# A change to a kernel

A Trainium2 kernel in Tile. Each change is traced through the code before it is run; then its result is given, and at the end why.

## The inputs

From the reference program:

~~~python
D_MODEL = 1024
BATCH = 1
SEQ = 256
DEPTH = 2
MEM_LEN = 256
GRID_W = 64
CHUNK = 128
Q_BLOCK = 128
EPS = 1e-6
GM_GROUPS = 4
GM_GROUP_DIM = 128
GM_WIDTH = GM_GROUPS * GM_GROUP_DIM
HEAD_DIM = 64
N_Q_HEADS = 8
N_KV_HEADS = 2
Q_PER_KV = N_Q_HEADS // N_KV_HEADS
ATT_WIDTH = N_Q_HEADS * HEAD_DIM
KV_WIDTH = N_KV_HEADS * HEAD_DIM
ROPE_THETA = 10000.0
MIX_WIDTH = GM_WIDTH + ATT_WIDTH
IN_WIDTH = 2 * GM_WIDTH + ATT_WIDTH + 2 * KV_WIDTH
SPLITS = (GM_WIDTH, 2 * GM_WIDTH, 2 * GM_WIDTH + ATT_WIDTH, 2 * GM_WIDTH + ATT_WIDTH + KV_WIDTH)
X_HEADS = 4
X_HEAD_DIM = D_MODEL // X_HEADS
N_EXPERTS = 16
EC_FACTOR = 2
EXPERT_FF = 1024
RWKV_HEADS = 8
RWKV_HEAD_DIM = 64
RWKV_DIM = RWKV_HEADS * RWKV_HEAD_DIM
DECAY_LORA = 64
ICLR_LORA = 64
GATE_LORA = 128
LNX_EPS = 64e-5
MLA_HEADS = 8
QK_NOPE_DIM = 64
QK_ROPE_DIM = 32
V_HEAD_DIM = 64
Q_LORA_RANK = 256
KV_LORA_RANK = 128
NEG_INF = -1e30
FFN_DIM = 2816
CONV_WIDTH = 3
NORM_EPS = 1e-6
MAX_POS_OFFSET = 1024
def setup_inputs(seed=0):
    out = dict(first_inputs(seed))
    for name, value in second_inputs(seed + 1).items():
        if name != "x":
            out[name + "_2"] = value
    return out
def setup_inputs(seed=0):
    import zlib
    import numpy as np
    out = dict(_drawn_inputs(seed))
    spreads = {}
    factors = {'xattn_norm_g': 4.088,
     'attn_norm_2': 2.767,
     'iclr_base_2': 2.971,
     'lnx_w_2': 6.483,
     'lnx_b_2': 6.608,
     'q_norm_2': 8.0,
     'kv_norm_2': 7.12,
     'conv_b_2': 3.676,
     'final_norm_2': 7.883,
     'ffn_norm_2': 2.969}
    for name, (base, spread) in spreads.items():
        noise = np.random.default_rng([zlib.crc32(name.encode()), seed]).standard_normal(out[name].shape)
        drawn = base * np.exp(spread * noise) if base else spread * noise
        out[name] = jnp.asarray(drawn.astype(out[name].dtype))
    for name, factor in factors.items():
        out[name] = (out[name] * factor).astype(out[name].dtype)
    return out
~~~

## The kernel

This version passes the check below. Parts that the changes do not touch are left out, as marked.

~~~python
import math
from contextlib import ExitStack, contextmanager
from types import SimpleNamespace
import numpy as np
import concourse.bass as bass
import concourse.tile as tile
from concourse import mybir
from concourse._compat import with_exitstack
F32 = mybir.dt.float32
F32R = mybir.dt.float32r
I32 = mybir.dt.int32
AF = mybir.ActivationFunctionType
ALU = mybir.AluOpType
AX = mybir.AxisListType
PSUM = bass.MemoryType.PSUM
P = 128
T = 256
NT = T // P
NTT = NT
D = 1024
KD = D // P
EPS = 1e-6
FIRST = dict(bufs={"1": 5, "2": 4, "4": 14, "u4": 6, "k4": 7}, slot=1024, ring={"": 7, "k": 3},
             spl={"": 3, "k": 3}, psum={"": 4, "u": 2, "k": 2})
EARLY = [("", 10), ("/", 3), ("k/", 3)]
EXPERT_SLOTS = [("*", 7), ("k*", 3), ("u", 6), ("k", 7)]
SECOND = dict(bufs={"1": 3, "2": 7, "4": 15, "m0": 2, "m1": 3, "m2": 4, "m4": 4, "g4": 4}, slot=1024,
              ring={"": 4, "g": 4}, spl={"": 4, "g": 4}, psum={"": 4, "m": 2, "g": 2})
C = 32
SPLIT = 512
DEC = math.exp(-0.5)
def const_tables():
    f = np.float32
    p = np.arange(P)
    both = {"ident": np.eye(P, dtype=f)}
    one, two = {}, {}
    one["rsel"] = (p[:, None] % 32 == np.arange(16)[None, :]).astype(f)
    one["iota"] = np.tile(np.arange(1, 33, dtype=f), (P, 1))
    n_pairs = 16
    rows = T // 64
    row_id = np.repeat(np.arange(rows, dtype=f), 64)
    col_id = np.tile(np.arange(64, dtype=f), rows)
    freqs = np.exp(f(-math.log(10000.0)) * np.arange(n_pairs, dtype=f) / f(n_pairs)).astype(f)
    ang = np.concatenate([row_id[:, None] * freqs, col_id[:, None] * freqs], axis=-1).astype(f)
    cs, sn = np.cos(ang).astype(f), np.sin(ang).astype(f)
    c2 = np.repeat(cs, 2, axis=1)
    s2 = np.stack([-sn, sn], axis=-1).reshape(T, 64)
    one["ropeC"] = c2.reshape(NT, P, 64).transpose(1, 0, 2).reshape(P, NT * 64)
    one["ropeS"] = s2.reshape(NT, P, 64).transpose(1, 0, 2).reshape(P, NT * 64)
    two["ones"] = np.ones((P, P), f)
    two["ones64"] = (p[:, None] // 64 == p[None, :] // 64).astype(f)
    two["strict"] = (p[:, None] < p[None, :]).astype(f)
    two["below"] = (p[:, None] // C > p[None, :] // C).astype(f)
    two["incl"] = (p[:, None] <= p[None, :]).astype(f)
    two["causal"] = np.where(p[None, :] <= p[:, None], 0.0, -1e30).astype(f)
# ... lines 56 to 65 left out
    both["invf"] = np.tile(inv, (P, 1))
    unit = (2 * np.arange(16)[None, :, None] + (p // 64)[:, None, None]
            == np.arange(C)[None, None, :]).astype(f).reshape(P, 16 * C)
    tables, off = [], {}
    for i, parts in enumerate((both, one, two)):
        at = 0
# ... lines 72 to 76 left out
CST, CST_OFF, LOADED = const_tables()
COLS = [
    ("mix_norm_g", 8), ("xattn_norm_g", 8), ("ffn_norm_g", 8), ("branch_norm_g", 8), ("gm_b_s", 4),
    ("attn_norm_2", 8), ("ffn_norm_2", 8), ("mu_shift_2", 14), ("decay_base_2", 4), ("iclr_base_2", 4),
    ("k_k_2", 4), ("k_a_2", 4), ("r_k_2", 4), ("lnx_w_2", 4), ("lnx_b_2", 4), ("q_norm_2", 2),
    ("kv_norm_2", 1), ("conv_w_2", 66), ("conv_b_2", 22),
]
COL_OFF = {}
# ... lines 85 to 91 left out
NCOLS = _at + 16
ROWS = [("q_g", 64), ("q_s", 64), ("k_g", 64), ("k_s", 64), ("v_g", 512)]
ROW_OFF = {}
# ... lines 95 to 99 left out
NROWS = _at // 2
def lay_out(x):
# ... lines 102 to 127 left out
    return out
class Pair:
    def __init__(self, body, kt):
        self.p = [[body.sb([P, min(4, kt - k), T], "a", F32R) for k in range(0, kt, 4)] for _ in range(2)]
    def hi(self, k, n=1, s=slice(0, T)):
        v = self.p[0][k // 4][:, k % 4:k % 4 + n, s]
        return v[:, 0] if n == 1 else v
    def lo(self, k, n=1, s=slice(0, T)):
        v = self.p[1][k // 4][:, k % 4:k % 4 + n, s]
        return v[:, 0] if n == 1 else v
class Body:
    def __init__(self, tc, I, ctx):
        self.tc, self.nc, self.I = tc, tc.nc, I
        self.keep = ctx.enter_context(tc.tile_pool(name="keep", bufs=1))
        self.dram = ctx.enter_context(tc.tile_pool(name="dram", bufs=1, space=bass.MemoryType.DRAM))
        self.n = 0
        self.banks = []
        self.cst_t = {}
        self.fam = ""
        self.loads = 0
    def nm(self, s="t"):
        self.n += 1
        return f"{s}_{self.n}"
    def ps(self, *shape):
        fam = self.of(self.cfg["psum"])
        t = self.psp.tile([P, 512], F32, tag="ps" + fam, name=self.nm("ps"), bufs=self.cfg["psum"][fam])
        if not shape:
            return t
        n = 1
        for s in shape:
            n *= s
        v = t[:, :n]
        if len(shape) == 2:
            v = v.rearrange("p (a b) -> p a b", b=shape[1])
        elif len(shape) == 3:
            v = v.rearrange("p (a b c) -> p a b c", b=shape[1], c=shape[2])
        return v
    def phase(self, cfg):
        es = ExitStack()
        pool = lambda name, **k: es.enter_context(self.tc.tile_pool(name=self.nm(name), bufs=1, **k))
        self.psp = pool("psp", space=PSUM)
        self.wk = pool("wk", reuse_waits="tile")
        self.cfg = cfg
        return es
    def of(self, counts):
        return self.fam if self.fam in counts else ""
    @contextmanager
    def family(self, fam):
        old, self.fam = self.fam, fam
        yield
        self.fam = old
    def sb(self, shape, tag, dt=F32, bufs=None):
        n = 1
        for s in shape[1:]:
            n *= s
        kb = next(c for c in (0.25, 1, 2, 4) if n * 4 <= c * 1024)
        bufs = self.cfg["bufs"]
        key = f"{self.fam}{kb:.0f}"
        key = key if key in bufs else f"{max(kb, 1):.0f}"
        t = self.wk.tile([P, max(64, int(key[-1]) * 256)], dt, tag="c" + key, name=self.nm(tag), bufs=bufs[key])
        v = t[:shape[0], :n]
        if len(shape) == 2:
            return v
        names = "abcd"[:len(shape) - 1]
        return v.rearrange(f"p ({' '.join(names)}) -> p {' '.join(names)}",
                           **{c: w for c, w in zip(names[1:], shape[2:])})
    def tiny(self, shape, dt=F32, tag="tiny", bufs=9):
        n = 1
        for s in shape[1:]:
            n *= s
        assert n <= 32
        t = self.wk.tile([P, 32], dt, tag=self.fam + tag + str(dt), name=self.nm(tag), bufs=bufs)
        v = t[:shape[0], :n]
        if len(shape) == 3:
            v = v.rearrange("p (a b) -> p a b", b=shape[2])
        return v
    def cst(self, name):
        i, o, w = CST_OFF[name]
        return self.cst_t[i][:, o:o + w]
    def load_cst(self, pool, i):
        self.cst_t[i] = pool.tile([P, CST[i].shape[1]], F32, name=f"cst{i}")
        self.nc.scalar.dma_start(self.cst_t[i], self.I[f"cst{i}"])
    def col(self, name, l, i=0, w=1):
        o = COL_OFF[name, l] if l is not None else COL_OFF[name]
        return self.cols_t[:, o + i:o + i + w]
    def row(self, name, l):
        w = dict(ROWS)[name]
        o = ROW_OFF[name, 0]
        return self.rows_t[:, o:o + w]
    def bcast_dma(self, dst, src):
        n = src.shape[-1]
        self.nc.sync.dma_start(dst, bass.AP(tensor=src.tensor, offset=src.offset, ap=[[0, P], [1, n]]))
    def mm(self, out, lhsT, rhs, start=True, stop=True, **k):
        self.nc.tensor.matmul(out, lhsT, rhs, start=start, stop=stop, skip_group_check=True, **k)
    def tr(self, out, in_):
        n = in_.shape[0]
        self.nc.tensor.transpose(out, in_, self.cst("ident")[:n, :n])
    def rsqrt(self, out, s, tmp):
        v = self.nc.vector
        t = tmp()
        v.tensor_scalar(out.bitcast(I32), s.bitcast(I32), -0.5, float(0x5F3759DF), op0=ALU.mult, op1=ALU.add)
        for _ in range(3):
            v.scalar_tensor_tensor(t, out, -0.5, out, op0=ALU.mult, op1=ALU.mult)
            v.tensor_tensor(t, t, s, op=ALU.mult)
            v.scalar_tensor_tensor(out, t, 1.5, out, op0=ALU.add, op1=ALU.mult)
    def rstd_cols(self, ss, width, eps=EPS):
        v = self.nc.vector
        s, m, r, t = (self.tiny([P, NT]) for _ in range(4))
        v.tensor_scalar(s, ss, 1.0 / width, eps, op0=ALU.mult, op1=ALU.add)
        v.tensor_scalar(m, ss, -0.5 / width, -0.5 * eps, op0=ALU.mult, op1=ALU.add)
        v.tensor_scalar(r.bitcast(I32), s.bitcast(I32), -0.5, float(0x5F3759DF), op0=ALU.mult, op1=ALU.add)
        for _ in range(3):
            for c in (slice(c, c + 1) for c in range(NT)):
                v.scalar_tensor_tensor(t[:, c], r[:, c], m[:, c], r[:, c], op0=ALU.mult, op1=ALU.mult)
            for c in (slice(c, c + 1) for c in range(NT)):
                v.scalar_tensor_tensor(r[:, c], t[:, c], 1.5, r[:, c], op0=ALU.add, op1=ALU.mult)
        return r
    def wload(self, view, src, name="w"):
        fam = self.of(self.cfg["ring"])
        t = self.wk.tile([P, self.cfg["slot"]], F32, tag="w" + fam, name=self.nm(name), bufs=self.cfg["ring"][fam])
        t = view(t)
        self.nc.sync.dma_start(t, src)
        return t
    def wchunk(self, w, k0, kn, n0, nn, name="w"):
        src = w[k0 * P:(k0 + kn) * P, n0:n0 + nn].rearrange("(k p) n -> p k n", p=P)
        return self.wload(lambda t: t[:, :kn * nn].rearrange("p (k n) -> p k n", n=nn), src, name)
    def chunks(self, K, nn):
        step = min(K, self.cfg["slot"] // nn)
        return [(k, min(step, K - k)) for k in range(0, K, step)]
    def feat(self, act, w, k0, K, n0, nt, outs=None):
        outs = outs or self.feat_banks(nt)
        for k, kn in self.chunks(K, nt * P):
            wt = self.wchunk(w, k0 + k, kn, n0, nt * P)
            self.gemm_feat(act, k, wt, kn, 0, nt, outs, k == 0, k + kn == K)
        return outs
    def tok(self, act, w, k0, K, n0, nn, outs=None, start=True, stop=True, ak0=0):
        outs = outs or [self.ps(nn) for _ in range(NT)]
        for k, kn in self.chunks(K, nn):
            wt = self.wchunk(w, k0 + k, kn, n0, nn)
            self.gemm_tok(act, ak0 + k, wt, kn, 0, nn, outs, start and k == 0, stop and k + kn == K)
        return outs
    def part(self, c, dt=F32R):
        fam = self.of(self.cfg["spl"])
        return self.wk.tile([P, SPLIT], dt, tag="s" + c + fam, name=self.nm("w" + c), bufs=self.cfg["spl"][fam])
    def split(self, w, shape):
        n = 1
        for s in shape:
            n *= s
        vw = lambda t: t[:, :n] if len(shape) == 1 else t[:, :n].rearrange("p (a b) -> p a b", b=shape[1])
        h, lo = (vw(self.part(c)) for c in "hl")
        self.nc.scalar.activation(h, w, AF.Copy)
        self.nc.vector.tensor_tensor(lo, w, h.bitcast(F32), op=ALU.subtract)
        return h, lo
    def act_pair(self, kt):
        return Pair(self, kt)
    def mm3(self, out, a, b, start, stop):
        self.mm(out, a[0], b[0], start, False)
        self.mm(out, a[1], b[0], False, False)
        self.mm(out, a[0], b[1], False, stop)
    def gemm_tok(self, act, ak0, w, kn, n0, nn, outs, start=True, stop=True):
        step = max(1, SPLIT // nn)
        for k in range(0, kn, step):
            kk = min(step, kn - k)
            h, lo = self.split(w[:, k:k + kk, n0:n0 + nn], [kk, nn])
            for j in range(kk):
                for t in range(NT):
                    s = slice(t * P, (t + 1) * P)
                    a = (act.hi(ak0 + k + j, 1, s), act.lo(ak0 + k + j, 1, s))
                    self.mm3(outs[t], a, (h[:, j], lo[:, j]), start and k + j == 0, stop and k + j == kn - 1)
    def gemm_feat(self, act, ak0, w, kn, n0, nt, outs, start=True, stop=True):
        nn = nt * P
        step = max(1, SPLIT // nn)
        for k in range(0, kn, step):
            kk = min(step, kn - k)
            h, lo = self.split(w[:, k:k + kk, n0:n0 + nn], [kk, nn])
            for j in range(kk):
                b = (act.hi(ak0 + k + j), act.lo(ak0 + k + j))
                for f in range(nt):
                    s = slice(f * P, (f + 1) * P)
                    first = start and k + j == 0 and f % 2 == 0
                    self.mm3(outs[f], (h[:, j, s], lo[:, j, s]), b, first, stop and k + j == kn - 1)
    def feat_banks(self, nt):
        out = []
        for f in range(0, nt, 2):
            b = self.ps(2, T)
            pair = [b[:, 0], b[:, 1]]
            out += pair
            self.banks.append((pair[0], b))
        return out[:nt]
    def rstd_tok(self, x, width, eps=EPS):
        nc = self.nc
        ss = self.tiny([P, NT])
        for t in range(NT):
            j = self.sb([P, D], "junk")
            if t % 2 == 0:
                nc.scalar.activation(j[:, :width], x[t], AF.Square, accum_out=ss[:, t:t + 1])
            else:
                nc.vector.scalar_tensor_tensor(j[:, :width], x[t], 1.0, x[t], op0=ALU.mult, op1=ALU.mult,
                                               accum_out=ss[:, t:t + 1])
        nc.vector.tensor_scalar(ss, ss, 1.0 / width, eps, op0=ALU.mult, op1=ALU.add)
        r = self.tiny([P, NT])
        self.rsqrt(r, ss, lambda: self.tiny([P, NT]))
        return r
    def scaled(self, x, r, width=D):
        xs = []
        for t in range(NT):
            xs.append(self.sb([P, width], f"xs{width}"))
            self.nc.vector.tensor_scalar(xs[t], x[t], r[:, t:t + 1], None, op0=ALU.mult)
        return xs
    def evac_pair(self, dst, k, src, g=None, n=1, s=slice(0, T)):
        nc = self.nc
        h, lo = dst.hi(k, n, s), dst.lo(k, n, s)
        if g is None:
            nc.scalar.activation(h, src, AF.Copy)
            nc.vector.tensor_tensor(lo, src, h.bitcast(F32), op=ALU.subtract)
        else:
            nc.scalar.activation(h, src, AF.Copy, scale=g)
            nc.vector.scalar_tensor_tensor(lo, src, g, h.bitcast(F32), op0=ALU.mult, op1=ALU.subtract)
    def transposed(self, x, kt, g, dst):
        for k in range(0, kt, 2):
            n = min(2, kt - k)
            b = self.ps(2, T)
            for j in range(n):
                for t in range(NT):
                    self.tr(b[:, j, t * P:(t + 1) * P], x[t][:, (k + j) * P:(k + j + 1) * P])
            for j in range(n):
                self.evac_pair(dst, k + j, b[:, j], g(k + j))
    def norm_begin(self, gname, l, pair=True):
        n = SimpleNamespace(g=lambda k: self.col(gname, l, k), ss=self.tiny([P, NT, 2]))
        n.T = self.act_pair(KD) if pair else [self.sb([P, 4, T], "xT") for _ in range(2)]
        return n
    def turn_half(self, n, i):
        nc = self.nc
        for k in range(4 * i, 4 * i + 4, 2):
            b = self.ps(2, T)
            for j in range(2):
                for t in range(NT):
                    self.tr(b[:, j, t * P:(t + 1) * P], self.x[t][:, (k + j) * P:(k + j + 1) * P])
            for j in range(2):
                if isinstance(n.T, Pair):
                    self.evac_pair(n.T, k + j, b[:, j], n.g(k + j))
                elif j:
                    nc.vector.tensor_scalar(n.T[i][:, k % 4 + j], b[:, j], n.g(k + j), None, op0=ALU.mult)
                else:
                    nc.scalar.activation(n.T[i][:, k % 4 + j], b[:, j], AF.Copy, scale=n.g(k + j))
    def norm_half(self, n, i):
        self.turn_half(n, i)
        self.squares(n, i)
        if i:
            n.r = self.rstd(n.ss)
    def squares(self, n, i):
        nc = self.nc
        for t in range(NT):
            j = self.sb([P, 512], "junk")
            x = self.x[t][:, i * 512:(i + 1) * 512]
            if t % 2 == 0 or hasattr(n, "last"):
                nc.scalar.activation(j, x, AF.Square, accum_out=n.ss[:, t, i:i + 1])
            else:
                nc.vector.scalar_tensor_tensor(j, x, 1.0, x, op0=ALU.mult, op1=ALU.mult,
                                               accum_out=n.ss[:, t, i:i + 1])
    def rstd(self, ss):
        s, r = self.tiny([P, NT]), self.tiny([P, NT])
        self.nc.vector.tensor_tensor(s, ss[:, :, 0], ss[:, :, 1], op=ALU.add)
        self.nc.vector.tensor_scalar(s, s, 1.0 / D, EPS, op0=ALU.mult, op1=ALU.add)
        self.rsqrt(r, s, lambda: self.tiny([P, NT]))
        return r
    def norm(self, gname, l, pair=True):
        n = self.norm_begin(gname, l, pair)
        for i in range(2):
            self.norm_half(n, i)
        return n
    def rows_of(self, r):
        nc = self.nc
        b = self.ps(T)
        for t in range(NT):
            d = self.sb([P, P], "diag")
            nc.vector.tensor_scalar(d, self.cst("ident"), r[:, t:t + 1], None, op0=ALU.mult)
            self.mm(b[:, t * P:(t + 1) * P], self.cst("ones"), d)
        out = self.sb([P, T], "rows")
        nc.scalar.activation(out, b, AF.Copy)
        return out
    def out_gemm(self, act, w, k0, K, add, norm, fams=None):
        def adds(outs, i):
            for t in range(NT):
                add(t, self.x[t][:, i * 512:(i + 1) * 512], outs[t])
        h = K // 2
        if fams:
            outs = []
            for i in range(2):
                with self.family(fams[i]):
                    outs.append([self.ps(512) for _ in range(NT)])
                self.tok(act, w, k0, h, i * 512, 512, outs[i], stop=False)
            self.tok(act, w, k0 + h, K - h, 0, 512, outs[0], start=False, ak0=h)
# ... lines 421 to 425 left out
            self.tok(act, w, k0 + h + q, K - h - q, 512, 512, outs, start=False, ak0=h + q)
        else:
            adds(self.tok(act, w, k0, K, 0, 512), 0)
            outs = self.tok(act, w, k0, h, 512, 512, stop=False)
# ... lines 430 to 432 left out
        self.norm_half(norm, 1)
    def plain_add(self, t, xs, y):
        self.nc.vector.tensor_tensor(xs, y, xs, op=ALU.add)
    def scaled_add(self, r):
        def add(t, xs, y):
            self.nc.vector.scalar_tensor_tensor(xs, y, r[:, t:t + 1], xs, op0=ALU.mult, op1=ALU.add)
        return add
    def setup(self):
        nc, I, k = self.nc, self.I, self.keep
        self.load_cst(k, 0)
        xt = k.tile([P, NT, D], F32, name="x")
# ... lines 444 to 448 left out
        self.cols_t = k.tile([P, NCOLS], F32, name="cols")
        nc.scalar.dma_start(self.cols_t, I["cols"])
        self.rCC = k.tile([P, NT, 2, 16], F32, name="rCC")
        self.rSS = k.tile([P, NT, 2, 16], F32, name="rSS")
    def mem_norm(self):
        m = [self.sb([P, D], "mem") for _ in range(NT)]
        for t in range(NT):
            self.nc.sync.dma_start(m[t], self.I["mem"][t * P:(t + 1) * P])
        r = self.rstd_tok(m, D)
        ms = self.scaled(m, r)
        self.memT = self.act_pair(KD)
        self.transposed(ms, KD, lambda k: self.col("mem_norm_g", None, k), self.memT)
    def mem_kv(self, l):
        nc = self.nc
# ... lines 463 to 474 left out
    def softmax(self, s, p, scale):
        nc = self.nc
        a = s.shape[1]
        mx, nb, sm, rs = (self.tiny([P, a]) for _ in range(4))
        nc.vector.tensor_reduce(mx, s, axis=AX.X, op=ALU.max)
        nc.vector.tensor_scalar(nb, mx, scale, -1.0, op0=ALU.mult, op1=ALU.mult)
        for i in range(a):
            nc.scalar.activation(p[:, i], s[:, i], AF.Exp, bias=nb[:, i:i + 1], scale=scale,
                                 accum_out=sm[:, i:i + 1])
        nc.vector.reciprocal(rs, sm)
        return rs
    def turned(self, dst, p, act):
        a, kt = dst.shape[1], dst.shape[2]
        b = self.ps(a, kt, P)
        for j in range(a):
            for k in range(kt):
                self.tr(b[:, j, k], p[:, j, k * P:(k + 1) * P])
        if act:
            self.nc.scalar.activation(dst, b, AF.Copy)
        else:
            self.nc.vector.tensor_copy(dst, b)
    def mixer1(self, l, norm):
        nc, I = self.nc, self.I
# ... lines 498 to 518 left out
        qk = [self.sb([P, 640], "qk") for _ in range(NT)]
        ss = self.tiny([P, NT, 10])
        for t in range(NT):
            nc.scalar.activation(vv[:, t], pkv[t][:, 128:256], AF.Copy, scale=r[:, t:t + 1])
            j = self.sb([P, D], "junk")
            nc.scalar.activation(j[:, :512], pq[t], AF.Square, scale=r[:, t:t + 1])
            nc.scalar.activation(j[:, 512:640], pkv[t][:, :128], AF.Square, scale=r[:, t:t + 1])
            nc.vector.tensor_reduce(ss[:, t], j[:, :640].rearrange("p (h d) -> p h d", d=64), axis=AX.X, op=ALU.add)
        nc.vector.tensor_scalar(ss, ss, 1.0 / 64, EPS, op0=ALU.mult, op1=ALU.add)
        rq = self.tiny([P, NT, 10])
        self.rsqrt(rq, ss, lambda: self.tiny([P, NT, 10]))
        nc.vector.tensor_tensor(rq, rq, r[:, :, None].to_broadcast([P, NT, 10]), op=ALU.mult)
        for t in range(NT):
            tmp = self.sb([P, 640], "rope")
            for src, o, nh, i in ((pq[t], 0, 8, 0), (pkv[t][:, :128], 512, 2, 1)):
# ... lines 534 to 536 left out
                A = rA[:, i, t][:, None, :].to_broadcast([P, nh, 64])
# ... lines 538 to 540 left out
                for e in range(2):
                    nc.vector.tensor_tensor(tv[:, :, :, e], sv[:, :, :, 1 - e],
                                            Bv[:, None, :, e].to_broadcast([P, nh, 32]), op=ALU.mult)
            nc.vector.tensor_tensor(tmp, tmp, qk[t], op=ALU.add)
            nc.vector.tensor_tensor(qk[t].rearrange("p (h d) -> p h d", d=64),
                                    tmp.rearrange("p (h d) -> p h d", d=64),
                                    rq[:, t, :, None].to_broadcast([P, 10, 64]), op=ALU.mult)
        qT = self.sb([P, 4, T], "qT")
        kT = self.sb([P, 2, T], "kT2")
        for g in range(2):
            b = self.ps(2, T)
            for j in range(2):
                for t in range(NT):
                    c0 = (2 * g + j) * P
                    self.tr(b[:, j, t * P:(t + 1) * P], qk[t][:, c0:c0 + P])
            nc.scalar.activation(qT[:, 2 * g:2 * g + 2], b, AF.Copy)
        ksw = self.sb([P, NT, 2, 64], "ksw")
# ... lines 558 to 562 left out
        for t in range(NT):
            self.tr(b[:, 0, t * P:(t + 1) * P], qk[t][:, 512:640])
            self.tr(b[:, 1, t * P:(t + 1) * P], ksw[:, t].rearrange("p h d -> p (h d)"))
        nc.scalar.activation(kT, b, AF.Copy)
        aT = self.act_pair(4)
        o = self.sb([P, NT, 8, 64], "o")
        ssa = self.tiny([P, NT])
        def scores(t, i):
            b = self.ps(2, T)
            for h in (i, i + 4):
                hp = slice((h % 2) * 64, (h % 2) * 64 + 64)
                var = 0 if (h % 2) == (h // 4) else 1
                self.mm(b[:, h // 4], qT[hp, h // 2, t * P:(t + 1) * P], kT[hp, var])
            return b
        def finish(t):
            b = self.ps(4, P)
            for j in range(4):
                self.tr(b[:, j], o[:, t, 2 * j:2 * j + 2].rearrange("p h d -> p (h d)"))
            for j in range(4):
                self.evac_pair(aT, j, b[:, j], self.col("branch_norm_g", l, 4 + j), 1, slice(t * P, (t + 1) * P))
        banks = [scores(0, i) for i in range(4)]
        for t in range(NT):
            pr = [self.sb([P, 2, 2, T], "pr") for _ in range(2)]
            PT = [self.sb([P, 2, 2, 2, P], "PT") for _ in range(2)]
# ... lines 587 to 590 left out
            for i in range(4):
                self.turned(PT[i // 2][:, i % 2], pr[i // 2][:, i % 2], i % 2)
                if t + 1 < NT and i:
                    nxt.append(scores(t + 1, i - 1))
            b = self.ps(2, 4, 64)
# ... lines 596 to 603 left out
            for i in range(4):
                nc.vector.tensor_tensor(o[:, t, i::4], b[:, :, i], rs[i][:, :, None].to_broadcast([P, 2, 64]),
                                        op=ALU.mult)
            j = self.sb([P, 512], "junk")
            nc.scalar.activation(j, o[:, t].rearrange("p h d -> p (h d)"), AF.Square, accum_out=ssa[:, t:t + 1])
        finish(NT - 1)
        with self.family("u"):
# ... lines 611 to 613 left out
            for t in range(NT):
# ... lines 615 to 619 left out
                for g in range(4):
                    s = slice(g * P, (g + 1) * P)
                    nc.vector.scalar_tensor_tensor(gm[:, t, s], b[:, g], self.col("gm_b_s", l, g), u[:, t, s],
                                                   op0=ALU.add, op1=ALU.mult)
            gml = [gm[:, t] for t in range(NT)]
            rg = self.rstd_tok(gml, 512)
            gT = self.act_pair(4)
            self.transposed(gml, 4, lambda k: self.col("branch_norm_g", l, k), gT)
        with self.family("k"):
            self.mem_norm()
# ... lines 630 to 641 left out
    def cross(self, l, norm):
        nc, I = self.nc, self.I
# ... lines 644 to 648 left out
        def queries(i):
            qT = self.sb([P, 4, T], "xqT")
            with self.family("u" if i else ""):
                outs = self.feat(hT, I["xattn_w_q"][l], 0, KD, i * 512, 4)
            for f in range(0, 4, 2):
# ... lines 654 to 663 left out
        def attend(i, banks):
            for t in range(NT):
                pr = self.sb([P, 2, T], "xpr")
                PT = self.sb([P, 2, 2, P], "xPT")
# ... lines 668 to 681 left out
        attend(1, nxt)
        nxt = self.norm_begin("ffn_norm_g", l, False)
        self.out_gemm(oT, I["xattn_w_o"][l], 0, KD, self.plain_add, nxt, "uk")
        return nxt
    def expert_chunks(self, l):
        I = self.I
        wg, wu, wd = I["w_gate"][l], I["w_up"][l], I["w_down"][l]
        slots = [f for f, n in EXPERT_SLOTS for _ in range(n)]
# ... lines 690 to 693 left out
        def load(fam, src):
            with self.family(fam.strip("*/")):
# ... lines 696 to 700 left out
                if "*" in fam:
                    t = self.wload(lambda t: t, src)
                else:
                    t = self.sb([P, D], "w")
                    self.nc.sync.dma_start(t, src)
                return [t[:, :512], t[:, 512:]]
        def rest():
            for i, src in enumerate(order):
                if i in early:
                    yield early[i]
                    continue
                yield load(slots[self.loads % len(slots)], src)
                self.loads += 1
        early = {len(slots) + i: load(f, order[len(slots) + i])
                 for i, f in enumerate(f for f, n in EARLY for _ in range(n))}
        return rest()
    def moe(self, l, norm, nxt):
        nc, I = self.nc, self.I
        E = 16
# ... lines 720 to 735 left out
        nc.vector.scalar_tensor_tensor(nb, mx, -1.0, r, op0=ALU.mult, op1=ALU.mult)
        aff = self.tiny([P, NT, E])
        sm = self.tiny([P, NT])
        for t in range(NT):
            nc.scalar.activation(aff[:, t], lg[:, t], AF.Exp, bias=nb[:, t:t + 1], scale=r[:, t:t + 1],
                                 accum_out=sm[:, t:t + 1])
        rs = self.tiny([P, NT])
        xs = [self.sb([P, D], "xs") for _ in range(NT)]
        for t in range(NT):
            nc.scalar.activation(xs[t], self.x[t], AF.Copy, scale=r[:, t:t + 1])
        nc.vector.reciprocal(rs, sm)
        nc.vector.tensor_tensor(aff, aff, rs[:, :, None].to_broadcast([P, NT, E]), op=ALU.mult)
        ap = self.ps(T)
        for t in range(NT):
            self.tr(ap[:E, t * P:(t + 1) * P], aff[:, t])
        z = self.sb([E, 2, T], "topk")
        nc.vector.tensor_copy(z[:, 0], ap[:E])
        m8 = self.tiny([E, 8])
        for i in range(4):
            nc.vector.max(m8, z[:, 0])
            nc.vector.match_replace(z[:, 0], m8, z[:, 0], -1.0)
        nc.vector.tensor_scalar(z[:, 0], z[:, 0], 0.0, None, op0=ALU.is_lt)
        nc.vector.tensor_tensor_scan(z[:, 1], z[:, 0], z[:, 0], 0.0, ALU.add, ALU.bypass)
        nc.vector.tensor_tensor(z[:, 1], z[:, 1], z[:, 0], op=ALU.mult)
        sp = self.ps(NT, E)
        for t in range(NT):
            self.tr(sp[:, t], z[:, 1, t * P:(t + 1) * P])
        slot = self.tiny([P, NT, E])
        nc.vector.tensor_copy(slot, sp)
        oh = self.sb([P, NT, E, 32], "oh")
        ohg = self.sb([P, NT, E, 32], "ohg")
        def one_hot(e, n):
            for t in range(NT):
                nc.vector.tensor_tensor(oh[:, t, e:e + n], self.cst("iota")[:, None, :].to_broadcast([P, n, 32]),
                                        slot[:, t, e:e + n, None].to_broadcast([P, n, 32]), op=ALU.is_equal)
        def gather(e):
            xg = self.sb([P, KD, P], "xg")
            for h in range(2):
                b = self.ps(4, P)
                for j in range(4):
                    k = 4 * h + j
                    for t in range(NT):
                        self.mm(b[:, j], xs[t][:, k * P:(k + 1) * P],
                                oh[:, t, e:e + 4].rearrange("p e c -> p (e c)"), start=(t == 0), stop=(t == 1))
                for j in range(4):
                    k = 4 * h + j
                    nc.vector.tensor_scalar(xg[:, k], b[:, j], self.col("ffn_norm_g", l, k), None, op0=ALU.mult)
            return xg
        one_hot(0, 4)
        xg = gather(0)
        one_hot(4, E - 4)
        for t in range(NT):
            nc.vector.tensor_tensor(ohg[:, t], oh[:, t], aff[:, t, :, None].to_broadcast([P, E, 32]), op=ALU.mult)
        for e in range(E):
            if e and e % 4 == 0:
                xg = gather(e)
            if e == 2 and l == 0:
                self.angles()
            cp = self.ps(T)
            ce = self.sb([P, NT, 4, 32], "ce")
            nc.gpsimd.tensor_copy(ce, ohg[:, :, e, :][:, :, None, :].to_broadcast([P, NT, 4, 32]))
            for t in range(NT):
                self.tr(cp[:, t * P:(t + 1) * P], ce[:, t].rearrange("p a b -> p (a b)"))
            cT = self.sb([P, T], "cT")
            nc.vector.tensor_copy(cT, cp)
            with self.family("u"):
                gu = self.ps()
            es = slice((e % 4) * 32, (e % 4) * 32 + 32)
            for k in range(KD):
                wv = [next(chunks) for _ in range(2)]
                for j in range(4):
                    self.mm(gu[32 * j:32 * j + 32, :], xg[:, k, es],
                            wv[j // 2][j % 2],
                            start=(k == 0), stop=(k == KD - 1), tile_position=(0, 32 * j))
            gs = self.sb([P, 512], "gs")
            nc.scalar.activation(gs, gu, AF.Copy)
            tp = self.ps(4, P)
            for j in range(4):
                self.tr(tp[:, j], gs[:, j * P:(j + 1) * P])
            sg = self.sb([P, 4, 64], "sg")
            hT = self.sb([P, 4, 64], "hTe")
            nc.scalar.activation(sg, tp[:, :, 0:64], AF.Silu)
            nc.vector.tensor_tensor(hT, tp[:, :, 64:128], sg, op=ALU.mult)
            with self.family("k"):
                yb = [self.ps() for _ in range(2)]
            for q in range(2):
                wv = [next(chunks) for _ in range(4)]
                for n in range(2):
                    for j in range(4):
                        self.mm(yb[n][32 * j:32 * j + 32, :], hT[:, j, q * 32:q * 32 + 32],
                                wv[j][n], start=(q == 0), stop=(q == 1),
                                tile_position=(0, 32 * j))
            ys = self.sb([P, D], "ys")
            nc.scalar.activation(ys[:, :512], yb[0], AF.Copy)
            nc.vector.tensor_copy(ys[:, 512:], yb[1])
            for n in range(2):
                for t in range(NT):
                    ob = self.ps()
                    self.mm(ob, cT[:, t * P:(t + 1) * P], ys[:, n * 512:(n + 1) * 512])
                    xv = self.x[t][:, n * 512:(n + 1) * 512]
                    nc.vector.tensor_tensor(xv, ob, xv, op=ALU.add)
                if e == E - 1:
                    if n == 0:
                        norm = nxt()
                    (self.norm_half if hasattr(norm, "T") else self.squares)(norm, n)
        return norm
    def stats(self, **k):
        return SimpleNamespace(**k, ss=self.keep.tile([P, NT, 2], F32, name=self.nm("stats")))
    def final_gain(self, g):
        gt = self.sb([P, D], "fing")
        self.bcast_dma(gt, g)
        return gt
    def between(self, stats):
        g, l = "attn_norm_2", 0
        norm = self.norm_begin(g, l)
        both = self.tiny([P, KD])
        self.nc.vector.tensor_tensor(both, self.col(g, l, 0, KD), self.col("final_norm_g", None, 0, KD), op=ALU.mult)
        norm.g = lambda k: both[:, k:k + 1]
        gt = self.final_gain(self.I["fin1"])
        for i in range(2):
            self.turn_half(norm, i)
        def late():
            r = self.rstd(stats.ss)
            for i in range(2):
                c = slice(i * 512, (i + 1) * 512)
                for t in range(NT):
                    self.nc.vector.scalar_tensor_tensor(self.x[t][:, c], self.x[t][:, c], r[:, t:t + 1], gt[:, c],
                                                        op0=ALU.mult, op1=ALU.mult)
                self.squares(norm, i)
            rn = self.rstd(norm.ss)
            norm.r = self.tiny([P, NT])
            self.nc.vector.tensor_tensor(norm.r, r, rn, op=ALU.mult)
        norm.late = late
        return norm
    def finish(self, stats, out):
        nc = self.nc
        gt = self.final_gain(self.I["fin2"])
        cut = [slice(0, 512), slice(512, 1024)]
        for t in range(NT):
            nc.vector.tensor_tensor(self.x[t][:, cut[0]], self.x[t][:, cut[0]], gt[:, cut[0]], op=ALU.mult)
        s = self.tiny([P, NT])
        nc.vector.tensor_tensor(s, stats.ss[:, :, 0], stats.ss[:, :, 1], op=ALU.add)
        r = self.rstd_cols(s, D)
        for t in range(NT):
            for i in range(2):
                x, rt = self.x[t][:, cut[i]], r[:, t:t + 1]
                if i:
                    nc.vector.scalar_tensor_tensor(x, x, rt, gt[:, cut[1]], op0=ALU.mult, op1=ALU.mult)
                else:
                    nc.scalar.activation(x, x, AF.Copy, scale=rt)
                (nc.sync if i else nc.scalar).dma_start(out[t * P:(t + 1) * P, cut[i]], x)
    def first(self, depth=2):
        nc, I = self.nc, self.I
        es = self.phase(FIRST)
        self.load_cst(self.wk, 1)
        norm = self.norm("mix_norm_g", 0)
        for l in range(depth):
            norm = self.mixer1(l, norm)
            norm = self.cross(l, norm)
            norm = self.moe(l, norm, (lambda: self.norm_begin("mix_norm_g", l + 1)) if l + 1 < depth else self.stats)
        es.close()
        return norm
    def first_consts(self, l):
        nc, I, k = self.nc, self.I, self.wk
        self.rows_t = k.tile([P, NROWS], F32, name=self.nm("rows"), tag="rows")
        self.bcast_dma(self.rows_t, I["rows"][l:l + 1])
        self.wsT = k.tile([P, 4, P], F32, name=self.nm("wsT"), tag="wsT")
        nc.sync.dma_start(self.wsT, I["wsT"][l].rearrange("p (g i) -> p g i", g=4))
        self.wr = k.tile([P, KD, 32], F32, name=self.nm("wr"), tag="wr")
        nc.gpsimd.memset(self.wr, 0.0)
        nc.sync.dma_start(self.wr[:, :, :16], I["wr"][l].rearrange("p (k e) -> p k e", e=16))
    def second(self, stats, out, depth=2):
        es = self.phase(SECOND)
        norm = self.between(stats)
        self.second_consts()
        for l in range(depth):
            norm = self.mixer2(l, norm)
            norm = self.ffn(l, norm, self.norm_begin("attn_norm_2", l + 1) if l + 1 < depth else self.stats(last=True))
        self.finish(norm, out)
        es.close()
    def second_consts(self):
        nc, k = self.nc, self.wk
        self.load_cst(k, 2)
        self.uz = k.tile([P, 4, 2 + T], F32, name="uz")
        nc.gpsimd.memset(self.uz[:, :, 0:2], 0.0)
        self.uzi = 0
    def angles(self):
        nc, v = self.nc, self.nc.vector
        pos = self.sb([P, NT], "pos", I32)
        nc.scalar.dma_start(pos, self.I["pos"])
        pf = self.tiny([P, NT])
        v.tensor_copy(pf, pos)
        c1 = 6.28125
        c2 = float(np.float32(2 * math.pi - c1))
        c2 = float(np.frombuffer((np.frombuffer(np.float32(c2).tobytes(), np.uint32) & np.uint32(0xFFFFF000)).tobytes(), np.float32)[0])
        c3 = float(np.float32(2 * math.pi - c1 - c2))
        big = 12582912.0
        lim = float(np.float32(3.1415925))
        ang = self.tiny([P, NT, 16])
        for t in range(NT):
            v.tensor_scalar(ang[:, t], self.cst("invf"), pf[:, t:t + 1], None, op0=ALU.mult)
        for turn, add, dst in ((0.0, 0.0, self.rSS[:, :, 1]), (0.25, math.pi / 2, self.rCC[:, :, 0])):
            n = self.tiny([P, NT, 16])
            v.tensor_scalar(n, ang, 1.0 / (2 * math.pi), turn, op0=ALU.mult, op1=ALU.add)
            v.tensor_scalar(n, n, big, None, op0=ALU.add)
            v.tensor_scalar(n, n, -big, None, op0=ALU.add)
            a = self.tiny([P, NT, 16])
            v.scalar_tensor_tensor(a, n, -c1, ang, op0=ALU.mult, op1=ALU.add)
            v.scalar_tensor_tensor(a, n, -c2, a, op0=ALU.mult, op1=ALU.add)
            v.scalar_tensor_tensor(a, n, -c3, a, op0=ALU.mult, op1=ALU.add)
            if add:
                v.tensor_scalar(a, a, add, None, op0=ALU.add)
            v.tensor_scalar(a, a, lim, -lim, op0=ALU.min, op1=ALU.max)
            nc.scalar.activation(dst, a, AF.Sin)
        v.tensor_copy(self.rCC[:, :, 1], self.rCC[:, :, 0])
        v.tensor_scalar(self.rSS[:, :, 0], self.rSS[:, :, 1], -1.0, None, op0=ALU.mult)
    def shifted(self, dst, src, l, i, om, rows):
        nc = self.nc
        z = self.uz[:, self.uzi % 4]
        self.uzi += 1
        nc.vector.tensor_tensor(z[:, 2:], src, rows, op=ALU.mult)
        nc.scalar.activation(dst, z[:, 2:], AF.Copy, scale=om[:, i:i + 1])
        nc.vector.scalar_tensor_tensor(dst, z[:, 1:1 + T], self.col("mu_shift_2", l, i), dst, op0=ALU.mult, op1=ALU.add)
    def mixer2(self, l, norm):
        nc, I = self.nc, self.I
# ... lines 961 to 963 left out
        om = self.tiny([P, 14])
        v.tensor_scalar(om, self.col("mu_shift_2", l, 0, 14), -1.0, 1.0, op0=ALU.mult, op1=ALU.add)
        b = self.feat_banks(2)
        pql = [self.ps(256) for _ in range(NT)]
# ... lines 968 to 986 left out
        for g in range(2):
# ... lines 988 to 993 left out
            for j in range(2):
                f = 2 * g + j
                nc.scalar.activation(sig[:, f], bz[:, j], AF.Sigmoid, bias=self.col("decay_base_2", l, f))
                nc.scalar.activation(ic[:, f], bi[:, j], AF.Sigmoid, bias=self.col("iclr_base_2", l, f))
        def shifted4(n0, i0):
            dst = self.sb([P, 4, T], "rkv")
            outs = self.feat(hT, w, 0, KD, n0, 4)
            for f in range(4):
                self.shifted(dst[:, f], outs[f], l, i0 + f, om, rows)
            return dst
# ... lines 1004 to 1011 left out
        with self.family("g"):
            G = []
            for g in range(4):
                outs = self.feat(hT, w, 0, KD, 2208 + g * 512, 4)
                gt = self.sb([P, 4, T], "G")
                for f in range(0, 4, 2):
                    v.tensor_tensor(gt[:, f:f + 2], self.pairview(outs, f), rows[:, None, :].to_broadcast([P, 2, T]),
                                    op=ALU.mult)
                nc.scalar.activation(gt, gt, AF.Sigmoid)
# ... lines 1021 to 1038 left out
    def pairview(self, outs, f):
        return next(b for o, b in self.banks if o is outs[f])
    def mla_latents(self, l, pql, pkl, r):
        nc = self.nc
        v = nc.vector
        ss = self.tiny([P, NT, 2])
        for t in range(NT):
            j = self.sb([P, T], "junk")
            nc.scalar.activation(j, pql[t], AF.Square, scale=r[:, t:t + 1], accum_out=ss[:, t, 0:1])
            j = self.sb([P, T], "junk")
            nc.scalar.activation(j[:, :P], pkl[t][:, :P], AF.Square, scale=r[:, t:t + 1], accum_out=ss[:, t, 1:2])
        v.tensor_scalar(ss[:, :, 0], ss[:, :, 0], 1.0 / 256, EPS, op0=ALU.mult, op1=ALU.add)
        v.tensor_scalar(ss[:, :, 1], ss[:, :, 1], 1.0 / 128, EPS, op0=ALU.mult, op1=ALU.add)
        rs = self.tiny([P, NT, 2])
        self.rsqrt(rs, ss, lambda: self.tiny([P, NT, 2]))
        v.tensor_tensor(rs, rs, r[:, :, None].to_broadcast([P, NT, 2]), op=ALU.mult)
        ql = self.sb([P, NT, 256], "ql")
        kl = self.sb([P, NT, 128], "kl")
# ... lines 1057 to 1067 left out
        qlT = self.act_pair(2)
        self.transposed([ql[:, t] for t in range(NT)], 2, lambda k: self.col("q_norm_2", l, k), qlT)
        klT = self.act_pair(1)
        self.transposed([kl[:, t] for t in range(NT)], 1, lambda k: self.col("kv_norm_2", l, k), klT)
        return qlT, klT, kpe
    def mla(self, l, lat):
        nc, I = self.nc, self.I
        v = nc.vector
        qlT, klT, kpe = lat
        H = 4
# ... lines 1078 to 1080 left out
        for g in range(2):
# ... lines 1082 to 1086 left out
            for t in range(NT):
                src = outs[t].rearrange("p (h d) -> p h d", d=96)
                dst = qs[:, t]
                nc.scalar.activation(dst[:, :, 0:64], src[:, :, 0:64], AF.Copy)
                bc = lambda tab: tab[:, None, :].to_broadcast([P, H, 16])
                for e in range(2):
                    a, o = slice(64 + 16 * e, 80 + 16 * e), slice(80 - 16 * e, 96 - 16 * e)
# ... lines 1094 to 1112 left out
            for t in range(NT):
# ... lines 1114 to 1120 left out
                PT = self.sb([P, H, nk, P], "mPT")
# ... lines 1122 to 1141 left out
    def inverse(self, NT):
        nc = self.nc
        v = nc.vector
        d1 = self.dram.tile([16, 4, C, C], F32, name=self.nm("d1"))
        d2 = self.dram.tile([16, 4, C, C], F32, name=self.nm("d2"))
        X = self.sb([P, 16, C], "X")
# ... lines 1148 to 1152 left out
        N = self.sb([P, C, C], "N")
# ... lines 1154 to 1162 left out
        XT = [self.sb([P, 8, P], "XT") for _ in range(2)]
# ... lines 1164 to 1172 left out
    def rwkv_keys(self, l, k0, sig, ic):
# ... lines 1174 to 1177 left out
        L = self.sb(S4, "L")
# ... lines 1179 to 1227 left out
        XT = self.inverse([self.products(bt, At, None, t) for t in range(NTT)])
        N = [self.products(At, bt, "below", t) for t in range(NTT)]
# ... lines 1230 to 1253 left out
    def rwkv(self, l, o, r, vv, gup, pg):
# ... lines 1255 to 1258 left out
        at = lambda m, h: m[:, 4 * (h % 2) + h // 2]
        def tokens(src, name):
            b = self.ps(4, P)
            for f in range(4):
                self.tr(b[:, f], src[:, f])
            d = self.sb([P, 8, 64], name)
            nc.scalar.activation(d, b.rearrange("p f (h j) -> p (f h) j", j=64), AF.Copy)
            return d
        def per_head(b, m, x, first, last):
            for h in range(8):
                self.mm(b[:, h], at(m, h), x[:, h], start=first and h == 0, stop=last)
        def mul(a, c):
            d = self.sb([P, 8, P], "mul")
            for e in range(2):
                b = self.ps(4, P)
                for f in range(4):
                    self.mm(b[:, f], a[:, 4 * e + f], c[:, 4 * e + f])
                if e:
                    v.tensor_copy(d[:, 4:], b)
                else:
                    nc.scalar.activation(d[:, :4], b, AF.Copy)
            return d
# ... lines 1281 to 1290 left out
        for t in range(NTT):
            ts = slice(t * P, (t + 1) * P)
            vt = tokens(vv[:, :, ts], "vt")
            if t == 0:
# ... lines 1295 to 1298 left out
                KV = self.sb([P, 4, 64], "KV")
# ... lines 1300 to 1317 left out
        MT, M = mul(N[0], XT[0]), mul(XT[0], N[0])
        QT = mul(M, MT)
        for t in range(NTT):
# ... lines 1321 to 1328 left out
            U = self.sb([P, 8, 64], "U")
# ... lines 1330 to 1338 left out
            if t == 0:
# ... lines 1340 to 1346 left out
                MT, QT = nxt[0], mul(nxt[1], nxt[0])
# ... lines 1348 to 1351 left out
            Y = Yk[t]
# ... lines 1353 to 1381 left out
    def ffn(self, l, norm, nxt):
        nc, I = self.nc, self.I
# ... lines 1384 to 1386 left out
        F = 2816
        NF = F // P
# ... lines 1389 to 1391 left out
        def down(hh, c0, n, h):
            self.tok(hh, wdn, c0, n, h * 512, 512, acc[h], start=(c0 == 0), stop=(c0 + n == NF))
# ... lines 1394 to 1421 left out
        add = self.scaled_add(norm.r)
# ... lines 1423 to 1428 left out
def build(tc, I, out, parts=None):
    with ExitStack() as ctx:
        b = Body(tc, I, ctx)
        b.setup()
        if parts is None:
            b.second(b.first(), out)
        else:
            parts(b)
            nc = tc.nc
            nc.sync.dma_start(out.rearrange("(t p) d -> p t d", p=P), b.xall)
def kernel(**inputs):
# ... lines 1440 to 1443 left out
    for name, a in lay_out(inputs).items():
        arrays[f"in_{name}_dram"] = a
        aps[name] = nc.dram_tensor(f"in_{name}_dram", a.shape, mybir.dt.from_np(a.dtype), kind="ExternalInput").ap()
    out = nc.dram_tensor("out_0_dram", (T, D), F32, kind="ExternalOutput").ap()
# ... lines 1448 to 1452 left out
~~~

## The check

Each version is built for the chip and then run in the instruction-level simulator with its race detector on. The run must end, and the outputs must be finite and agree with the reference within bounds. A version can fail by a data race, a semaphore race, a deadlock, NaN or inf, wrong values, a read of memory that it has not written, or a refusal by the build. The simulator fills memory that was never written with NaN and refuses most reads of bytes that still belong to an earlier tile. Tile gives a tile its slot at its first write; tiles of one tag take their slots in the order in which the code first writes them, while other ready work may be reordered; a deadlock over slots is found when the kernel is built. The race detector takes semaphore waits and drains, with what follows from them, as order. Queue order serves between TensorE's matmuls and transposes, except in the row-tile case below; on another engine it does not order a compute instruction's write after an earlier compute instruction's read, whatever the distance. It also counts as data races, when nothing orders them, two engines on one PSUM bank and 32-partition quadrant, reads included; two matmuls from different row tiles of one tiling mode into one bank and quadrant; and two Pool instructions in which different Q7 cores both read or both write the same 16 partitions, the cores being counted from each operand's start partition. A wait on an engine's compute instruction covers its earlier compute instructions. Most reads of SBUF or PSUM bytes last written under another tensor's name are refused, padding included.

## Change 1, to the kernel above

~~~diff
--- before.py
+++ after.py
@@ -22,7 +22,7 @@
 EPS = 1e-6
 FIRST = dict(bufs={"1": 5, "2": 4, "4": 14, "u4": 6, "k4": 7}, slot=1024, ring={"": 7, "k": 3},
              spl={"": 3, "k": 3}, psum={"": 4, "u": 2, "k": 2})
-EARLY = [("", 10), ("/", 3), ("k/", 3)]
+EARLY = [("", 11), ("/", 3), ("k/", 3)]
 EXPERT_SLOTS = [("*", 7), ("k*", 3), ("u", 6), ("k", 7)]
 SECOND = dict(bufs={"1": 3, "2": 7, "4": 15, "m0": 2, "m1": 3, "m2": 4, "m4": 4, "g4": 4}, slot=1024,
               ring={"": 4, "g": 4}, spl={"": 4, "g": 4}, psum={"": 4, "m": 2, "g": 2})
@@ -374,7 +374,7 @@
         self.turn_half(n, i)
         self.squares(n, i)
         if i:
-            n.r = self.rstd(n.ss)
+            n.r = self.rstd(n.ss) if isinstance(n.T, Pair) else self.rstd_cols(self.sums(n.ss), D)
     def squares(self, n, i):
         nc = self.nc
         for t in range(NT):
@@ -385,9 +385,12 @@
             else:
                 nc.vector.scalar_tensor_tensor(j, x, 1.0, x, op0=ALU.mult, op1=ALU.mult,
                                                accum_out=n.ss[:, t, i:i + 1])
+    def sums(self, ss):
+        s = self.tiny([P, NT])
+        self.nc.vector.tensor_tensor(s, ss[:, :, 0], ss[:, :, 1], op=ALU.add)
+        return s
     def rstd(self, ss):
-        s, r = self.tiny([P, NT]), self.tiny([P, NT])
-        self.nc.vector.tensor_tensor(s, ss[:, :, 0], ss[:, :, 1], op=ALU.add)
+        s, r = self.sums(ss), self.tiny([P, NT])
         self.nc.vector.tensor_scalar(s, s, 1.0 / D, EPS, op0=ALU.mult, op1=ALU.add)
         self.rsqrt(r, s, lambda: self.tiny([P, NT]))
         return r
@@ -763,50 +766,48 @@
         slot = self.tiny([P, NT, E])
         nc.vector.tensor_copy(slot, sp)
         oh = self.sb([P, NT, E, 32], "oh")
-        ohg = self.sb([P, NT, E, 32], "ohg")
         def one_hot(e, n):
             for t in range(NT):
                 nc.vector.tensor_tensor(oh[:, t, e:e + n], self.cst("iota")[:, None, :].to_broadcast([P, n, 32]),
                                         slot[:, t, e:e + n, None].to_broadcast([P, n, 32]), op=ALU.is_equal)
-        def gather(e):
-            xg = self.sb([P, KD, P], "xg")
-            for h in range(2):
-                b = self.ps(4, P)
-                for j in range(4):
-                    k = 4 * h + j
-                    for t in range(NT):
-                        self.mm(b[:, j], xs[t][:, k * P:(k + 1) * P],
-                                oh[:, t, e:e + 4].rearrange("p e c -> p (e c)"), start=(t == 0), stop=(t == 1))
-                for j in range(4):
-                    k = 4 * h + j
-                    nc.vector.tensor_scalar(xg[:, k], b[:, j], self.col("ffn_norm_g", l, k), None, op0=ALU.mult)
-            return xg
+        def gather(e, xg, h):
+            b = self.ps(4, P)
+            for j in range(4):
+                k = 4 * h + j
+                for t in range(NT):
+                    self.mm(b[:, j], xs[t][:, k * P:(k + 1) * P],
+                            oh[:, t, e:e + 4].rearrange("p e c -> p (e c)"), start=(t == 0), stop=(t == 1))
+            for j in range(4):
+                k = 4 * h + j
+                nc.vector.tensor_scalar(xg[:, k], b[:, j], self.col("ffn_norm_g", l, k), None, op0=ALU.mult)
         one_hot(0, 4)
-        xg = gather(0)
-        one_hot(4, E - 4)
-        for t in range(NT):
-            nc.vector.tensor_tensor(ohg[:, t], oh[:, t], aff[:, t, :, None].to_broadcast([P, E, 32]), op=ALU.mult)
         for e in range(E):
-            if e and e % 4 == 0:
-                xg = gather(e)
+            if e % 4 == 0:
+                xg = self.sb([P, KD, P], "xg")
+                gather(e, xg, 0)
+                if e:
+                    gather(e, xg, 1)
             if e == 2 and l == 0:
                 self.angles()
-            cp = self.ps(T)
-            ce = self.sb([P, NT, 4, 32], "ce")
-            nc.gpsimd.tensor_copy(ce, ohg[:, :, e, :][:, :, None, :].to_broadcast([P, NT, 4, 32]))
-            for t in range(NT):
-                self.tr(cp[:, t * P:(t + 1) * P], ce[:, t].rearrange("p a b -> p (a b)"))
-            cT = self.sb([P, T], "cT")
-            nc.vector.tensor_copy(cT, cp)
             with self.family("u"):
                 gu = self.ps()
             es = slice((e % 4) * 32, (e % 4) * 32 + 32)
             for k in range(KD):
+                if e == 0 and k == 4:
+                    gather(e, xg, 1)
+                    one_hot(4, E - 4)
                 wv = [next(chunks) for _ in range(2)]
                 for j in range(4):
-                    self.mm(gu[32 * j:32 * j + 32, :], xg[:, k, es],
-                            wv[j // 2][j % 2],
+                    self.mm(gu[32 * j:32 * j + 32, :], xg[:, k, es], wv[j // 2][j % 2],
                             start=(k == 0), stop=(k == KD - 1), tile_position=(0, 32 * j))
+            cp = self.ps(T)
+            ce = self.sb([P, NT, 4, 32], "ce")
+            for t in range(NT):
+                nc.vector.tensor_scalar(ce[:, t], oh[:, t, e, None, :].to_broadcast([P, 4, 32]), aff[:, t, e:e + 1],
+                                        None, op0=ALU.mult)
+                self.tr(cp[:, t * P:(t + 1) * P], ce[:, t].rearrange("p a b -> p (a b)"))
+            cT = self.sb([P, T], "cT")
+            nc.vector.tensor_copy(cT, cp)
             gs = self.sb([P, 512], "gs")
             nc.scalar.activation(gs, gu, AF.Copy)
             tp = self.ps(4, P)
@@ -873,9 +874,7 @@
         cut = [slice(0, 512), slice(512, 1024)]
         for t in range(NT):
             nc.vector.tensor_tensor(self.x[t][:, cut[0]], self.x[t][:, cut[0]], gt[:, cut[0]], op=ALU.mult)
-        s = self.tiny([P, NT])
-        nc.vector.tensor_tensor(s, stats.ss[:, :, 0], stats.ss[:, :, 1], op=ALU.add)
-        r = self.rstd_cols(s, D)
+        r = self.rstd_cols(self.sums(stats.ss), D)
         for t in range(NT):
             for i in range(2):
                 x, rt = self.x[t][:, cut[i]], r[:, t:t + 1]
~~~

### Trace

1. The hunks in order.
 - `EARLY`: the first entry goes from 10 to 11 preloaded weight tiles of family "", tag `c4`, 14 slots.
 - `norm_half`: a norm whose `T` is not a `Pair` takes `rstd_cols(self.sums(n.ss), D)`, which uses tag `tiny`, 9 buffers.
 - `sums`: new; `rstd` now calls it.
 - `moe`: `ohg` goes. `gather` takes `(e, xg, h)`. For e = 0, half 1 and `one_hot(4, 12)` move into k == 4. `cp`, `ce` and `cT` move behind the gate and up matmuls. `ce` is now written by VectorE from `oh` and `aff`, not by Pool from `ohg`.
 - `finish`: the sum goes through `sums`.

2. Arithmetic of `rstd_cols`. `s = ss/width + eps` and `m = -0.5*ss/width - 0.5*eps`, so m = -s/2. Each round makes t = r·m·r and r = (t + 1.5)·r, the same Newton step as `rsqrt`, for columns 0 and 1. `NT` is 2 and the tiles are `[P, NT]`. Tiny tiles of this chain: `n.ss`, the sum (until s and m are written), s, m, r, t. That is at most six of nine, each released by its own chain. In `finish` the operations are unchanged. This part closes.

3. Values in `moe`. Old: `ohg = oh * aff`, and `ce` copied expert e four times. New: `ce[:, t] = oh[:, t, e, None, :].to_broadcast([P, 4, 32]) * aff[:, t, e:e + 1]`. The input has 4×32 elements and so has the output, and the scalar is a `[P, 1]` fp32 operand. The product is the same. VectorE may read these SBUF operands, and both start at partition 0.

4. Is `oh` complete when read? For e = 0, `gather` reads `oh[:, t, 0:4]`, written by `one_hot(0, 4)`. `ce` for e = 0..3 reads the same columns. At k == 4 of e = 0, `one_hot(4, 12)` writes columns 4..15, which are first read by `gather(4, …)`. Each read follows its write in code, and Tile derives the waits.

5. Is `xg` complete when read? `gather(0, xg, 0)` writes k = 0..3. The loop reads `xg[:, k, es]` for k = 0..3, and then `if e == 0 and k == 4` writes k = 4..7 before `xg[:, 4]` is read. For e = 4, 8 and 12 both halves are written before the loop. No unwritten byte is read.

6. PSUM. The half-1 gather runs inside the open accumulation of `gu`. Its bank comes from tag `ps`, while `gu` is in `psu`, so its `start` clears other bits. All matmuls contract over 128 partitions, and `tile_position=(0, 32 * j)` varies columns only, so no row-tile pair arises. `cp` is now first written after the gate matmuls, still before `tp`. The four `ps` banks serve gather, `cp`, `tp` and `ob`, each evacuated without needing a later one.

7. Slots of `c4`. Tiles of 4 KiB in family "" in `moe`: the early weights, `xs` twice, `oh` (2·16·32·4 = 4096 bytes), `xg` (8·128·4 = 4096), formerly `ohg`, and `ys`. `z` and `gs` are 2 KiB; `ce`, `cT`, `sg` and `hT` are 1 KiB. The two `xT` tiles of the norm also sit in `c4`, but the router frees them without needing `xs`.

8. Which experts use the early tiles? `slots` has 7 + 3 + 6 + 7 = 23 entries, so the early keys are 23, 24, …. An expert consumes 8·2 + 2·4 = 24 chunks. Key 23 is the last down chunk of expert 0, and keys 24..33 belong to expert 1. So tile 23 is not released before the down matmuls of expert 0, nor are the other ten before the gate and up matmuls of expert 1 that read them. The call of `expert_chunks` is left out, but `chunks` is not made in the printed part of `moe`, which begins before `xs`; the preload therefore comes ahead of `xs` in code. The body of `load` for "/" is left out as well; the "" branch is printed: `t = self.sb([P, D], "w")`.

9. The count at the first write of `xg`. Before: 10 + 2 + 1 = 13 held, and `xg` took the 14th. After: 11 + 2 (`xs`) + 1 (`oh`) = 14 held, and `xg` is the 15th. What could free a slot? Early tile 23 needs the down matmuls of expert 0, which need `hT`, then `gu`, then `xg`. Tiles 24..33 come after it or need an `xg` too, since expert 1 reads the same `xg`. `xs` and `oh` are still read by both halves of `gather(0)` and by `gather(4)`. Every release depends on `xg`.

10. Does removing `ohg` pay for the extra tile? In the old order `ohg` was first written after `xg`, as the 15th. It did not feed the gate and up matmuls of expert 0, only `ce`, `cp` and `cT`. By data alone it could wait for tile 23. Yet `cp` precedes `tp` in tag `ps`, and with first writes in code order that wait should also have closed a cycle. The old kernel passes, so either one slot of slack lies in unseen lines, or that wait closed no cycle there. In the first case the new total of 15 fits as well. In the second the new wait is a pure data cycle. The printed lines show no slack: size, family and tag of each counted tile are in view.

11. `ys` at expert 0: keys 24..33 are 10 tiles, plus `xs`, `oh` and `xg`, which gives 14. `ys` waits for key 24, read by the k = 0 matmuls of expert 1. Those write `psu` and do not need `ys`, so this wait resolves, as it did before with 9 + 5.

12. Weighing. Values, reads, banks and operands close. What stays open is the 15th tile in 14 slots, where `xg` waits on weights that only work depending on `xg` releases. The build would find that cycle. The doubt is the one in step 10. The forecast is a deadlock over the slots of `c4`, with moderate confidence.

Verdict before the run: it deadlocks (chance of passing: 45 in 100).

### Result

The version deadlocked.

~~~text
DeadlockException: Deadlock detected!
Tile w_640_2757 (needed by I-2758, InstDMACopy from kernel.py::708) is waiting for a slot of tag 'cu4' of pool 'wk_2' (bufs=6); all of that tag's slots are held by w_580_2527, w_581_2529, w_582_2535, w_583_2537, w_584_2543, w_585_2545.
Tile w_624_2693 (needed by I-2694, InstDMACopy from kernel.py::249) is waiting for a slot of tag 'wk' of pool 'wk_2' (bufs=3); all of that tag's slots are held by w_576_2498, w_578_2519, w_579_2521.
Tile w_646_2781 (needed by I-2782, InstDMACopy from kernel.py::708) is waiting for a slot of tag 'ck4' of pool 'wk_2' (bufs=7); all of that tag's slots are held by w_595_2572, w_596_2574, w_597_2576, w_598_2578, w_599_2588, w_600_2590, w_601_2592.
Tile w_617_2671 (needed by I-2672, InstDMACopy from kernel.py::249) is waiting for a slot of tag 'w' of pool 'wk_2' (bufs=7); all of that tag's slots are held by w_569_2472, w_570_2474, w_571_2480, w_572_2482, w_573_2488, w_574_2490, w_575_2496.
Tile xg_566_2457 (needed by I-2467, InstTensorScalarPtr from kernel.py::782) is waiting for a slot of tag 'c4' of pool 'wk_2' (bufs=14); all of that tag's slots are held by oh_565_2454, w_527_2357, w_528_2359, w_529_2361, w_530_2363, w_531_2365, w_532_2367, w_533_2369, w_534_2371, w_535_2373, w_536_2375, w_537_2377, xs_558_2426, xs_559_2427.
If the tiles on a line above must be live at the same time, raise bufs= for their tag or give some of them another tag.
  line 1447, in kernel: with tile.TileContext(nc) as tc:
~~~

## Trying a fix

Step 9 found this: in the `c4` line, `w_527` to `w_537`, `xs_558`, `xs_559` and `oh_565` fill 14 slots before `xg_566`. The eleventh tile of `EARLY` set it off. Splitting `oh` into two `c2` tiles keeps that preload and gives `xg` a slot.

~~~diff
--- before.py
+++ after.py
@@ -766,8 +766,8 @@
         slot = self.tiny([P, NT, E])
         nc.vector.tensor_copy(slot, sp)
-        oh = self.sb([P, NT, E, 32], "oh")
+        oh = [self.sb([P, E, 32], "oh") for _ in range(NT)]
         def one_hot(e, n):
             for t in range(NT):
-                nc.vector.tensor_tensor(oh[:, t, e:e + n], self.cst("iota")[:, None, :].to_broadcast([P, n, 32]),
+                nc.vector.tensor_tensor(oh[t][:, e:e + n], self.cst("iota")[:, None, :].to_broadcast([P, n, 32]),
                                         slot[:, t, e:e + n, None].to_broadcast([P, n, 32]), op=ALU.is_equal)
         def gather(e, xg, h):
@@ -777,5 +777,5 @@
                 for t in range(NT):
                     self.mm(b[:, j], xs[t][:, k * P:(k + 1) * P],
-                            oh[:, t, e:e + 4].rearrange("p e c -> p (e c)"), start=(t == 0), stop=(t == 1))
+                            oh[t][:, e:e + 4].rearrange("p e c -> p (e c)"), start=(t == 0), stop=(t == 1))
             for j in range(4):
                 k = 4 * h + j
@@ -804,5 +804,5 @@
             ce = self.sb([P, NT, 4, 32], "ce")
             for t in range(NT):
-                nc.vector.tensor_scalar(ce[:, t], oh[:, t, e, None, :].to_broadcast([P, 4, 32]), aff[:, t, e:e + 1],
+                nc.vector.tensor_scalar(ce[:, t], oh[t][:, e, None, :].to_broadcast([P, 4, 32]), aff[:, t, e:e + 1],
                                         None, op0=ALU.mult)
                 self.tr(cp[:, t * P:(t + 1) * P], ce[:, t].rearrange("p a b -> p (a b)"))
~~~

At the first `xg`, `c4` holds 11 + 2 + 1 = 14. `ys` then waits only for tile 23, which the down matmuls of expert 0 release. In `c2`, `z`, two `oh` tiles and `gs` need at most the existing 4 slots, so no space is added. The values stay the same. The risk is a 2 KiB tile in left-out lines that stays live through `moe`; a pass is likely. Chance of passing: 82 in 100.

The patched version passed the check.

The run confirms that the build finds an order and that the values hold with eleven preloaded tiles; the patched version was not run on a chip. The patch cures the fault and gives up no part of the change. Its price is two slots of `c2` held until the last expert's `ce`. The forecast does not list the `junk` tiles of `squares`, also 2 KiB; the pass shows that they fit.

## Why change 1 failed

The deciding rule is in the message and the stated check: a tile waits for a free slot of its tag, and a wait whose releases all depend on that tile is a deadlock. Before the change the first entry of `EARLY` was 10, so `xg` took the last slot of its tag. Dropping `ohg` freed nothing there, since `ohg` was first written after `xg`.

On a chip. The build stops while the instructions are being ordered, so no program exists and nothing reaches a chip.

The trace in hindsight. The forecast of the trace was right, and for the real cause; steps 8 and 9 decided it.

Step 10 is false in "that wait should also have closed a cycle". By the count the old `ohg` was the fifteenth tile, and the old kernel passes, which refutes the claimed cycle. How `ohg` got its slot is shown by no run's message. The holder list settles the step's open doubt: at `xg` no slot of slack exists in unseen lines.

Step 7 leaves out four tiles of 4 KiB in `c4`: the `Pair` of the next norm, made by `norm = nxt()` in the last expert of layer 0. They are first written after the last `xg` of that layer, so the count at its first `xg` stands.

Step 8 rested partly on the left-out call of `expert_chunks`. The holders' numbers, with the weights below the `xs` tiles, bear out its order. The patched version passes with the larger preload, so the total on the tag at `xg` was the fault, not the preload itself.

To carry over. When a change adds tiles to a tag or holds them longer, as a larger preload does, list the tiles held at each later first write and find which use releases each; the wait is a deadlock only if every one of those releases depends on the waiting tile. A removed tile pays for the extra one at a first write only if it would have been held there.
